# A change to a kernel

A Trainium2 kernel in raw Bass. Each change is traced through the code before it is run; then its result is given, and at the end why.

## The inputs

From the reference program:

~~~python
D_MODEL = 2048
BATCH = 1
SEQ = 256
DEPTH = 2
CHUNK = 64
Q_BLOCK = 128
N_A = DEPTH // 2
N_B = DEPTH - N_A
PLE_DIM = 256
RMS_EPS = 1e-6
NEG_INF = -1e30
SB_HEAD_DIM = 128
SB_HEADS = D_MODEL // SB_HEAD_DIM
SB_WIDTH = SB_HEADS * SB_HEAD_DIM
QK_NOPE_DIM = 128
QK_ROPE_DIM = 64
V_HEAD_DIM = 128
MLA_HEADS = D_MODEL // V_HEAD_DIM
Q_LORA_RANK = D_MODEL // 4
KV_LORA_RANK = D_MODEL // 4
MLA_WIDTH = MLA_HEADS * V_HEAD_DIM
QK_HEAD_DIM = QK_NOPE_DIM + QK_ROPE_DIM
ROPE_THETA = 10000.0
DEPTH_2 = 1
N_META = 16
MIX_WIDTH = D_MODEL
GLA_WIDTH = MIX_WIDTH // 2
POOL_WIDTH = MIX_WIDTH - GLA_WIDTH
GLA_HEADS = 4
GLA_DV = GLA_WIDTH // GLA_HEADS
GLA_DK = GLA_DV // 2
GLA_KW = GLA_HEADS * GLA_DK
GATE_RANK = 16
GATE_TAU = 16.0
POOL_WINDOWS = (2, 4, 8, 16)
POOL_GROUPS = len(POOL_WINDOWS)
POOL_GC = POOL_WIDTH // POOL_GROUPS
D_FF = 4 * D_MODEL
EPS = 1e-6
D_IN = 2 * GLA_KW + 2 * GLA_WIDTH + GATE_RANK + POOL_WIDTH
_drawn_inputs = setup_inputs
def setup_inputs(seed=0):
    out = dict(first_inputs(seed))
    for name, value in second_inputs(seed + 1).items():
        if name != "x":
            out[name + "_2"] = value
    return out
def setup_inputs(seed=0):
    import zlib
    import numpy as np
    out = dict(_drawn_inputs(seed))
    spreads = {}
    factors = {'norm1_w_2': 5.315,
     'gate_b_2': 6.104,
     'gla_norm_w_2': 8.0,
     'norm2_w_2': 14.298,
     'final_norm_w_2': 7.708,
     'pool_scale_2': 3.217}
    for name, (base, spread) in spreads.items():
        noise = np.random.default_rng([zlib.crc32(name.encode()), seed]).standard_normal(out[name].shape)
        drawn = base * np.exp(spread * noise) if base else spread * noise
        out[name] = __import__('jax').numpy.asarray(drawn.astype(out[name].dtype))
    for name, factor in factors.items():
        out[name] = (out[name] * factor).astype(out[name].dtype)
    return out
~~~

## The kernel

This version passes the check below. Parts that the changes do not touch are left out, as marked.

~~~python
from contextlib import ExitStack
import numpy as np
import concourse.bass as bass
from concourse import mybir
F32 = mybir.dt.float32
F32R = mybir.dt.float32r
ALU = mybir.AluOpType
ACT = mybir.ActivationFunctionType
AX = mybir.AxisListType.X
P = 128
SEQ = 256
TT = SEQ // P
D = 2048
KT = D // P
CH = 512
# ... lines 16 to 21 left out
ROPE = 64
LORA = 512
LK = LORA // P
QHEAD = HD + ROPE
CHUNK = 64
META = 16
GLA_H = 4
DK = 128
DV = 256
GKW = GLA_H * DK
GRANK = 16
TAU = 16.0
WINDOWS = (2, 4, 8, 16)
PGC = 256
# ... lines 36 to 43 stand in the diff
UNIT = 1024
KVC = (LORA + ROPE) // 2
LEN = SEQ + META
LPAD = 2 * META + SEQ
# ... lines 48 to 53 left out
def plan():
    deep = KT // 2
    st = [
# ... lines 57 to 64 left out
        Stage("q2", "w_in_2", 1, deep, 2, CH), Stage("k2", "w_in_2", 2, 4, 4, PGC), Stage("v2", "w_in_2", 4, 4, 4, PGC),
        Stage("pu", "w_in_2", 4, 4, 4, PGC), Stage("r2", "w_in_2", 2, deep, 2, CH),
        Stage("pool", "pool_w_2", 2, 1, 4, PGC), Stage("out2", "w_out_2", 4, deep, 2, CH),
# ... lines 68 to 72 left out
        s.u0, s.c0 = u, c
# ... lines 74 to 76 left out
def join(*hooks):
    return {u: [f for h in hooks for f in h.get(u, [])] for u in sorted({u for h in hooks for u in h})}
# ... lines 79 to 106 left out
def build(nc, w, const, out):
    S, units = plan()
    table, where = constants()
    ctx = ExitStack()
    with ctx:
# ... lines 112 to 119 left out
        KB = 1024
# ... lines 121 to 125 left out
        nat = sb("nat", [P, TT, D], F32, nat_at)
# ... lines 127 to 141 left out
        x5hi, x5lo = bT[:, :, 0, :], bT[:, :, 1, :]
# ... lines 143 to 185 left out
        turn = sb("turn", [P, TT, 2, ROPE // 2], F32, r4 + 9 * KB)
        kraw = sb("kraw", [P, TT, 2, ROPE], F32, r4)
        vC = sb("vC", [P, TT, GLA_H * DV], F32, r0)
        kend = sb("kend", [P, TT, GKW], F32, r0 + 8 * KB)
# ... lines 190 to 192 left out
        kvM = sb("kvM", [P, DK + DV], F32, r0 + 29 * KB)
        vT = sb("vT", [P, 2 * GLA_H, LEN], F32, nat_at)
# ... lines 195 to 203 left out
        x4hi, x4lo = lhi_all[:, :, 2 * META:], llo_all[:, :, 2 * META:]
# ... lines 205 to 226 left out
        tp = [ctx.enter_context(nc.psum_tensor(f"tp{p}", [P, CH], F32)) for p in range(2)]
        xb = [ctx.enter_context(nc.psum_tensor(f"xb{p}", [P, CH], F32)) for p in range(2)]
# ... lines 229 to 233 left out
        GC = {"pre0": 0, "pre1": 16, "kv": 32, "norm1": 48, "norm2": 64, "kvl": 80, "ql": 84, "gla": 88, "pool": 90}
        RS = {"pre0": 0, "post": 1, "pre1": 2, "kvl": 3, "ql": 4, "norm1": 5, "norm2": 0, "final": 1, "norm2_sq": 3}
        sems = {}
        def sem(name):
            if name not in sems:
                sems[name] = ctx.enter_context(nc.semaphore(name))
            return sems[name]
# ... lines 241 to 243 left out
        evac_act, evac_dve = sem("evac_act"), sem("evac_dve")
        tp_full, tp_hi, tp_done = sem("tp_full"), sem("tp_hi"), sem("tp_done")
        x_done = sem("x_done")
# ... lines 247 to 254 stand in the diff
            for f in range(fs) if isinstance(fs, int) else fs:
                BATCH[name, f] = (n_all, n_split)
                n_all += 1
# ... lines 258 to 269 left out
        def norm_at(u):
            for name, key in (("ckv", "kv"), ("cq", "pre1")):
                if S[name].u0 <= u < S[name].u0 + S[name].chunks * S[name].units:
                    return GC[key] + (u - S[name].u0) % S[name].units * 2
            if S["attb"].u0 <= u < S["attb"].u0 + S["attb"].units:
                query, uu = slot_units((u - S["attb"].u0) // 6)[(u - S["attb"].u0) % 6]
                return None if query else GC["pre1"] + uu * 2
# ... lines 277 to 284 left out
        def unit_source(s, j, uu):
            if s.name == "pool":
                return w["pool_w_2"][0, 2 * j:2 * j + 2].rearrange("g (k p) n -> p (g k) n", p=P)
            base = {"uv2": 2 * CH, "v": 2 * D, "g": 3 * D, "q2": 0, "k2": GKW, "v2": V0,
                    "r2": V0 + GLA_H * DV, "pu": V0 + 2 * GLA_H * DV + GRANK}.get(s.name, 0)
# ... lines 290 to 310 left out
        def _(sp):
            def load(s, j, uu, r=0):
                u = s.u0 + j * s.units + uu if isinstance(j, int) else s.u0 + uu
                if u >= RING or not isinstance(r, int):
                    sp.wait_ge(lo_done, u - RING + 1 + r)
                dst = raw[:, u % RING, 0:s.kt * s.cols].rearrange("p (k n) -> p k n", k=s.kt)
                sp.dma_start(dst, unit_source(s, j, uu)).then_inc(raw_full[u % RING], 16)
# ... lines 318 to 322 left out
            sp.dma_start(tab[:, 0:P], const[:, 0:P]).then_inc(sem("ident_in"), 16)
            def norm_rows(name, i, key, n, done):
                src = w[name] if i is None else w[name][i]
                sp.dma_start(gains[GC[key]:GC[key] + n, 0:P], src.rearrange("(a b) -> a b", b=P)).then_inc(sem(done), 16)
            norm_rows("norm_pre", 0, "pre0", 16, "pre0_rows_in")
            rows = [("norm_pre", 1, "pre1", 16), ("kv_norm", None, "kv", 16),
                    ("norm1_w_2", 0, "norm1", 16), ("norm2_w_2", 0, "norm2", 16), ("kv_latent_norm", None, "kvl", 4),
                    ("q_latent_norm", 0, "ql", 4), ("gla_norm_w_2", 0, "gla", 2), ("pool_scale_2", 0, "pool", 8)]
            s = S["qk"]
            for uu in range(s.units):
                if uu == 0:
                    c = slice(0, 2 * P)
                    sp.dma_start(x[:, :, c], x_rows(w["x"][0])[:, :, c]).then_inc(sem("x_first_in"), 16)
                if uu == NCH + 2:
                    for l in range(2):
                        sp.dma_start(psrc[:, l], x_rows(w["p"][l, 0])).then_inc(sem(f"p_in{l}"), 16)
                load(s, 0, uu)
                if uu < NCH:
                    c = slice(uu * CH if uu else 2 * P, (uu + 1) * CH)
                    sp.dma_start(x[:, :, c], x_rows(w["x"][0])[:, :, c]).then_inc(sem(f"x_in{uu}"), 16)
            for name, i, key, n in rows:
                norm_rows(name, i, key, n, "gain_rows_in")
            sp.dma_start(tab[:, P:], const[:, P:]).then_inc(sem("tab_in"), 16)
            s = S["qk"]
            with sp.Fori(1, s.chunks) as j:
# ... lines 348 to 352 left out
            sp.wait_ge(sem("attA_o"), HEADS // 2)
            sp.dma_start(gains[:, :], w["norm_post"][0:1, :].to_broadcast((P, D))).then_inc(sem("post_in0"), 16)
# ... lines 355 to 358 left out
            for c in range(SLOTS):
                for query, uu in slot_units(c):
                    sp.wait_ge(lo_done, u - RING + 1)
                    if query:
                        src = w["w_uq"][0, uu * 2 * P:(uu + 1) * 2 * P, (c + 1) * 2 * QHEAD:(c + 2) * 2 * QHEAD]
                    else:
                        src = w["w_in_b"][0, uu * 2 * P:(uu + 1) * 2 * P, LORA + c // 2 * CH:LORA + (c // 2 + 1) * CH]
                    cols = 2 * QHEAD if query else CH
                    sp.dma_start(raw[:, u % RING, 0:2 * cols].rearrange("p (k n) -> p k n", k=2),
                                 src.rearrange("(k p) n -> p k n", p=P)).then_inc(raw_full[u % RING], 16)
                    u += 1
            stage("out_b", 0, 1)
            sp.wait_ge(sem("attB_o"), HEADS // 2)
            sp.dma_start(gains[:, :], w["norm_post"][1:2, :].to_broadcast((P, D))).then_inc(sem("post_in1"), 16)
# ... lines 373 to 375 left out
            sp.wait_ge(evac_dve, S["out_b"].c0 + 4)
            sp.dma_start(metax[0:META, :], w["meta_tokens_2"]).then_inc(sem("meta_in"), 16)
            latents = w["w_in_2"][0, :, V0 + 2 * GLA_H * DV:V0 + 2 * GLA_H * DV + GRANK].rearrange("(k p) n -> p k n", p=P)
            for j in (1, 2):
                stage("gate1", j, j + 1)
                half = slice((j - 1) * (KT // 2), j * (KT // 2))
# ... lines 382 to 388 stand in the diff
            for name in ("k2", "v2", "pu", "r2", "pool"):
                stage(name)
            sp.wait_ge(sem("gla_rs"), 1)
            sp.dma_start(gains[:, :], w["final_norm_w_2"].rearrange("(a b) -> a b", a=1).to_broadcast((P, D))).then_inc(sem("final_in"), 16)
            stage("out2")
# ... lines 394 to 396 left out
            for t in range(TT):
                for name, done, j in (("final_dve", 1, 2), ("final_act", 1, 0), ("final_dve", 2, 3), ("final_act", 2, 1)):
                    sp.wait_ge(sem(name), 2 * t + done)
                    c = slice(j * CH, (j + 1) * CH)
                    sp.dma_start(out[0, t * P:(t + 1) * P, c], nat[:, t, c]).then_inc(sem("stored"), 16)
            sp.wait_ge(sem("stored"), 16 * TT * NCH)
        @block.tensor
        def _(pe):
            b = [0]
            def product(s, j, hi, lo, r=0, rc=0, hooks={}, need=None, banks=None, behind=1, free=None):
                u, c = s.u0 + j * s.units, s.c0 + j
                bank = banks or acc[c % 2]
                if free:
                    free()
                elif c >= 2:
                    pe.wait_ge(evac_act, c - behind + rc)
                    pe.wait_ge(evac_dve, c - behind + rc)
                for uu in range(s.units):
                    for hook in hooks.get(uu, []):
                        hook()
                    if need:
                        operands(need, uu)
                    unit(u + uu, bank, hi, lo, uu * s.kt, s.kt, s.cols, uu == 0, uu == s.units - 1, r)
            def operands(name, uu):
                if name == "mixed" and uu >= 4:
                    pe.wait_ge(sem("pool_split"), uu - 3)
                elif (name, uu // 2) in MOVED:
                    pe.wait_ge(sem("split_lo"), MOVED.index((name, uu // 2)) + 1)
                else:
                    pe.wait_ge(tp_done, BATCH[name, uu][0] + 1)
# ... lines 427 to 439 left out
            def batch(parts, r=0):
                n = b[0]
                b[0] += 1
                if n >= 2:
                    pe.wait_ge(tp_done, n - 1 + r)
                for src, k, o in parts:
                    mm = pe.transpose(tp[n % 2][:, o:o + k], src, ident[0:k, 0:k])
                mm.then_inc(tp_full, 1)
            def pair(src, f):
                batch([(src[:, t, (2 * f + i) * P:(2 * f + i + 1) * P], P, i * SEQ + t * P) for i in range(2) for t in range(TT)])
# ... lines 450 to 453 left out
            def ready(name, f):
# ... lines 455 to 457 left out
                elif name in X_DONE:
                    pe.wait_ge(x_done, X_DONE[name] + j + 1)
                elif name == "mixed":
                    evacuated(S["r2"].c0 + j)
                elif name == "x5":
                    pe.wait_ge(evac_dve, S["out2"].c0 + j + 1)
                else:
                    evacuated(S["g"].c0 + j if name == "ogA" else gate_chunk_at(j))
            def turn(name, f):
                ready(name, f)
                assert BATCH[name, f][0] == b[0], (name, f)
                pair(x if name.startswith("x") else nat, f)
            def turns(name, plan):
                return {uu: [lambda f=f: turn(name, f) for f in fs] for uu, fs in plan.items()}
            def turn_part(name, f, c, par=None):
                evacuated(c)
                assert BATCH[name, f][0] == b[0], (name, f)
# ... lines 475 to 478 left out
            X_DONE = {"x1": 0, "x2": 4, "x3": 8, "x4": 12}
# ... lines 480 to 492 left out
            turn("x0", 0)
# ... lines 494 to 500 left out
            def columns_of(q, r=0, need=None, hooks={}):
                for uu in range(s.units):
                    for hook in hooks.get(uu, []):
                        hook()
                    if need:
                        pe.wait_ge(tp_done, BATCH[need, uu][0] + 1)
# ... lines 507 to 537 left out
            pe.wait_ge(tp_done, b[0])
# ... lines 539 to 550 left out
            def logits(c):
                if c == 0:
                    pe.wait_ge(sem("tab_in"), 16)
                    pe.wait_ge(tp_done, b[0])
# ... lines 555 to 599 left out
            for j in range(4):
                hooks = attention_of(3 + j)
                if j == 3:
                    hooks = join(hooks, {6: [lambda: pe.wait_ge(sem("attA_o"), HEADS // 2)]}, turns("ogA", OG_EARLY))
# ... lines 604 to 632 left out
            product(S["cq"], 0, ahi, alo, hooks=join({4: [kv_scaled]}, turns_staged("ckv", {5: [0, 1]}, c + 1, c), {7: [turn_k_rope]}))
            pe.wait_ge(tp_done, BATCH["ckv", 1][0] + 1)
# ... lines 635 to 652 left out
            for j in range(2):
                product(s, j, kvhi, kvlo)
# ... lines 655 to 696 left out
            pe.wait_ge(tp_done, b[0])
            for uu in range(s.units):
                query_unit(s.u0 + uu, uu, (*acc[s.c0 % 2], tp[0]))
            for j in range(2):
                product(S["uv2"], j, kvhi, kvlo)
            u = S["attb"].u0
            for c in range(SLOTS):
                more = c + 1 < SLOTS
                for k, (query, uu) in enumerate(slot_units(c)):
# ... lines 706 to 711 left out
                    if not more and k == 2:
                        for f in range(2):
                            turn("ogB", f)
# ... lines 715 to 728 left out
            post(1, "ogB", "x3", "x4")
            def turn_rs():
# ... lines 731 to 733 left out
                pe.wait_ge(tp_done, n - 1)
                ones = const_of("ones")
                pe.matmul(tp[n % 2][:, 0:META], ones[0:META, :], diagM[0:META, :], start=True, stop=True)
                for t in range(TT):
                    mm = pe.matmul(tp[n % 2][:, META + t * P:META + (t + 1) * P], ones, diag[:, t, :], start=True, stop=True)
# ... lines 739 to 745 stand in the diff
                    pe.matmul(xb[0][0:2 * GRANK, 0:LEN], gwT[:, kt, :], lhi[:, kt, :], start=kt == 0, stop=False)
                    mm = pe.matmul(xb[0][0:2 * GRANK, 0:LEN], gwT[:, kt, :], llo[:, kt, :], start=False, stop=kt == KT - 1)
                mm.then_inc(sem("latents"), 1)
            def gate_logits():
                pe.wait_ge(tp_done, b[0])
                pe.wait_ge(sem("gate_in"), 48)
# ... lines 752 to 778 left out
            def turn_decayed_queries(f):
                evacuated(S["q2"].c0)
                pe.wait_ge(sem("eG"), 8)
                batch([(stg[:, 0, t, (2 * f + i) * P:(2 * f + i + 1) * P], P, i * SEQ + t * P) for i in range(2) for t in range(TT)])
            def turn_keys(t):
                pe.wait_ge(sem("kend"), 1)
                batch([(kendT[:, h, t * P:(t + 1) * P], P, h * P) for h in range(GLA_H)])
            def turn_values(h):
                pe.wait_ge(evac_dve, S["v2"].c0 + h + 1)
                pe.wait_ge(sem("vT"), h + 1)
                batch([(vT[:, 2 * h + i, META + t * P:META + (t + 1) * P], P, t * DV + i * P) for t in range(TT) for i in range(2)])
            def turn_meta_rows():
                pe.wait_ge(sem("kend"), 2)
                pe.wait_ge(sem("vM"), 1)
                batch([(mT[:, i].rearrange("p h m -> p (h m)"), P, i * P) for i in range(3)])
            def columns(name, j, hooks={}):
# ... lines 795 to 800 left out
                for uu in range(s.units):
                    for hook in hooks.get(uu, []):
# ... lines 803 to 806 left out
                    for k in range(s.kt):
                        kt = uu * s.kt + k
                        for i in range(2):
                            o, wc = acc[c % 2][i][:, 0:LEN], slice(k * PGC + i * P, k * PGC + (i + 1) * P)
                            pe.matmul(o, whi[:, slot, wc], lhi[:, kt, :], start=first and k == 0, stop=False)
# ... lines 812 to 818 stand in the diff
            columns("v2", 0, {2: [sums_to_end]})
            columns("v2", 1, {1: [lambda f=f: turn_decayed_queries(f) for f in range(2)], 3: [lambda t=t: turn_keys(t) for t in range(TT)]})
            columns("v2", 2, {2: [lambda h=h: turn_values(h) for h in range(2)]})
            columns("v2", 3, {2: [lambda: turn_values(2)]})
            def head_in(h):
                dk, dv = slice(h * DK, (h + 1) * DK), slice(h * DV, (h + 1) * DV)
                if h == 0:
                    pe.wait_ge(tp_done, b[0])
# ... lines 827 to 832 left out
                pe.matmul(xb[0][:, 0:DV], kend[0:64, 0, dk], vC[0:64, 0, dv], start=True, stop=True)
                pe.matmul(xb[1][:, 0:DV], kend[64:P, 0, dk], vC[64:P, 0, dv], start=True, stop=True)
                pe.matmul(xb[0][:, DV:2 * DV], kend[0:64, 1, dk], vC[0:64, 1, dv], start=True, stop=True).then_inc(sem("gla_ds"), 1)
                if h == 0:
                    evacuated(S["v2"].c0 + 3)
                    for i, o in enumerate(meta_out):
                        rows = slice(i * 2 * META, i * 2 * META + META)
                        mm = pe.matmul(o, kvM[rows, 0:DK], kvM[rows, DK:], start=True, stop=True)
# ... lines 841 to 858 left out
            product(S["r2"], 0, x4hi, x4lo)
            def heads_out():
                pe.wait_ge(sem("gla_o"), GLA_H)
            product(S["r2"], 1, x4hi, x4lo, hooks=join({6: [heads_out]}, turns("mixed", MIXED_EARLY)))
# ... lines 863 to 883 left out
            for f in (2, 3):
                turn("mixed", f)
            for j in range(4):
                product(S["out2"], j, ahi, alo, need=None if j else "mixed", hooks={})
            def up(q, j):
# ... lines 889 to 892 left out
                elif j == 0:
                    evacuated(S["out2"].c0 + 2)
                elif j == 1:
                    pe.wait_ge(tp_done, b[0])
                    pe.wait_ge(sem("norm_ssum"), NORMS.index("norm2") + 1)
                    if q:
                        pe.wait_ge(sem("down_x0"), 4 * q)
                        pe.wait_ge(sem("up_z"), 4 * (n - 2))
                    else:
                        evacuated(S["out2"].c0 + 3)
                else:
# ... lines 904 to 911 stand in the diff
                    pe.wait_ge(lo_done, u + 1)
                    for two in ((0, 1), (2, 3)):
                        if first_x and first and two[0]:
                            pe.wait_ge(sem("norm2_squares"), 1)
                        for k in range(s.kt):
# ... lines 917 to 921 left out
                            for ct in two:
                                mm = pe.matmul(banks[ct][:, 0:SEQ], wlo[:, slot, wc[ct]], x5hi[:, kt, :], start=False, stop=end)
# ... lines 924 to 926 left out
            for q in range(DFF // D):
# ... lines 928 to 930 left out
                for j in range(4 if q < DFF // D - 1 else 3):
# ... lines 932 to 936 left out
                    product(s, j, ahi, alo, free=bank_out,
# ... lines 938 to 958 left out
        def _(act):
            ptr = [0]
            def split_to(target, r=0):
                for u in range(ptr[0], target):
# ... lines 963 to 968 left out
                    if cols == 2 * QHEAD:
                        for src, hi, _ in query_parts(u % RING):
                            m = act.activation(hi, src, ACT.Copy)
# ... lines 972 to 980 left out
            def along(s, j, hooks={}, r=0):
                for uu in range(s.units):
                    split_to(min(s.u0 + j * s.units + uu + 4, units), r)
                    for hook in hooks.get(uu, []):
                        hook()
            def his(name, dst, gain, plan):
                return {uu: [lambda f=f: hi_batch(name, f, dst, gain) for f in fs] for uu, fs in plan.items()}
            def hi_mixed(f):
                n = BATCH["mixed", f][0]
                act.wait_ge(tp_full, n + 1)
                src = tp[n % 2][:, :].rearrange("p (i t) -> p i t", i=2)
                for i in range(2):
                    g = GC["gla"] + i
                    m = act.activation(ahi[:, 2 * f + i, :], src[:, i, :], ACT.Copy, scale=gcol[:, g:g + 1])
# ... lines 995 to 999 left out
            def hi_batch(name, f, dst, gain=None, at=None):
                n, k = BATCH[name, f][0], f if at is None else at
                act.wait_ge(tp_full, n + 1)
                src = tp[n % 2][:, :].rearrange("p (i t) -> p i t", i=2)
                if gain is None:
                    m = act.activation(dst[:, 2 * k:2 * k + 2, :], src, ACT.Copy)
                else:
                    for i in range(2):
                        m = act.activation(dst[:, 2 * k + i, :], src[:, i, :], ACT.Copy, scale=gcol[:, gain + 2 * k + i:gain + 2 * k + i + 1])
                m.then_inc(tp_hi, 1)
            def bands_moved(name, c, q, par):
                if q == 0:
                    act.wait_ge(sem("flipped"), FLIPPED.index((name, c)) + 1)
                    if MOVED.index((name, c)):
                        act.wait_ge(sem("split_lo"), MOVED.index((name, c)))
                blocks = stg[:, par].rearrange("p t (f j b) -> p t f j b", f=QT, j=P // BLK)
                for i in range(P // BLK):
                    m = act.activation(mov[q * BLK:(q + 1) * BLK, :, i], blocks[i * BLK:(i + 1) * BLK, :, :, q, :], ACT.Copy)
                m.then_inc(sem("moved"), 1)
            def hi_moved(name, c, dst, gain=None):
                act.wait_ge(sem("moved"), P // BLK * (MOVED.index((name, c)) + 1))
                src = mov[:, :].rearrange("p t i f b -> p f (t i) b")
                to = dst[:, QT * c:QT * (c + 1), :].rearrange("p f (i b) -> p f i b", b=BLK)
                if gain is None:
                    m = act.activation(to, src, ACT.Copy)
                else:
                    for k in range(QT):
                        g = gain + QT * c + k
                        m = act.activation(to[:, k], src[:, k], ACT.Copy, scale=gcol[:, g:g + 1])
                m.then_inc(sem("split_hi"), 1)
# ... lines 1030 to 1038 left out
            def sqrt_of(norm, n=TT, width=D):
                act.wait_ge(sem("norm_ssum"), NORMS.index(norm) + 1)
# ... lines 1041 to 1046 left out
            act.wait_ge(tp_done, 1)
# ... lines 1048 to 1160 left out
            def post(layer, y, x1, x2, gain, norms):
# ... lines 1162 to 1189 left out
                for j in range(4):
                    c, p = s.c0 + j, (s.c0 + j) % 2
                    def last_squares(j=j):
                        act.wait_ge(x_done, 8 * layer + 4 + j)
# ... lines 1194 to 1201 left out
            def x_norm(layer, norms, junk=None):
                act.wait_ge(x_done, 8 * layer + 8)
                squares(norms, 3, x, junk)
                sqrt_of(norms)
            post(0, "ogA", "x1", "x2", None, "pre1")
# ... lines 1207 to 1213 left out
            along(s, 0, join(his("x2", ahi, None, LAST), {5: [lambda: x_norm(0, "pre1")]}))
# ... lines 1215 to 1217 left out
            along(s, 1)
# ... lines 1219 to 1226 left out
            along(s, 0, his("ckv", kvhi, GC["kvl"], {5: [0, 1]}))
# ... lines 1228 to 1231 left out
            for j in range(s.chunks):
# ... lines 1233 to 1236 left out
                along(s, j)
                if j == 1:
                    for f in range(2):
                        hi_batch("cq", f, cqhi, GC["ql"])
            def values_out(name, j, at, hooks={}):
                s = S[name]
                along(s, j, hooks)
# ... lines 1244 to 1269 left out
            along(S["uq"], 0)
# ... lines 1271 to 1302 left out
                    act.wait_ge(unit_used, u)
                    silu_out(acc[1], 0, "pre1")
            post(1, "ogB", "x3", "x4", GC["norm1"], "norm1")
            def queries_norm():
# ... lines 1307 to 1313 stand in the diff
            soft = [stg[:, 1, t, :] for t in range(TT)] + [msc[0:META, :]]
            def gate_abs():
                for t in range(TT + 1):
                    act.wait_ge(sem("graw"), t + 1)
# ... lines 1318 to 1342 left out
            def columns(name, j, dst, hooks={}):
                s = S[name]
                along(s, j, hooks)
# ... lines 1346 to 1349 left out
            for j, hooks in enumerate(({2: [exps_to_end]}, {}, {}, {})):
                columns("v2", j, vT[:, 2 * j, :], hooks)
            def head_out(h):
                act.wait_ge(sem("gla_out"), h + 1)
                act.activation(nat[:, :, h * DV:(h + 1) * DV], tp[1][:, :].rearrange("p (t d) -> p t d", t=TT), ACT.Copy).then_inc(sem("gla_o"), 1)
# ... lines 1355 to 1357 left out
                for t in range(TT):
# ... lines 1359 to 1361 left out
                    act.activation(msc[:, 0:DV], nat[:, t, h * DV:(h + 1) * DV], ACT.Square,
# ... lines 1363 to 1373 left out
            for j in range(2):
                p = (s.c0 + j) % 2
                along(s, j, join({0: [lambda: hi_pooled(3)]}, his_mixed(MIXED_EARLY)) if j else
                      {2 * g + 1: [lambda g=g: hi_pooled(g)] for g in range(3)})
                ended(s, j)
                for t in range(TT):
                    m = act.activation(stg[:, p, t, :], acc[p][t][:, :], ACT.Silu, scale=rs[:, RS["norm1"], t:t + 1])
                m.then_inc(evac_act, 1)
            s = S["pool"]
            for j in range(2):
                c = s.c0 + j
                split_to(s.u0 + j + 1 + 3)
                for g in range(2):
# ... lines 1387 to 1390 left out
                    for i in range(2):
                        n = GC["pool"] + 4 * j + 2 * g + i
# ... lines 1393 to 1408 left out
            s = S["out2"]
            for j in range(4):
                def last_squares(j=j):
                    act.wait_ge(evac_dve, s.c0 + j)
                    squares("norm2", j - 1, x)
                along(s, j, join({4: [last_squares]}, {6: [lambda j=j: hi_moved("x5", j - 1, x5hi, GC["norm2"])]}) if j else {2 * i + g: [lambda i=i, g=g: hi_pool(i, g)] for i in range(2) for g in range(2)})
                added(s, j)
            def x5_norm():
                act.wait_ge(evac_dve, S["out2"].c0 + 4)
                squares("norm2", 3, x, acc[(S["out2"].c0 + 3) % 2][0])
                sqrt_of("norm2")
# ... lines 1420 to 1424 left out
                return {1: [lambda: up_hi(n, 0), lambda: up_hi(n, 1)]}
            for q in range(DFF // D):
                s = S[f"up{q}"]
                for j in range(4):
# ... lines 1429 to 1435 stand in the diff
                    along(s, j, hooks)
                    n = 4 * q + j
                    if n >= 2:
# ... lines 1439 to 1446 left out
                for j in range(4):
                    along(s, j, {} if j else up_his(4 * q + 3))
# ... lines 1449 to 1452 left out
            for t in range(TT):
# ... lines 1454 to 1460 left out
                for j in range(2):
                    c = slice(j * CH, (j + 1) * CH)
                    act.wait_ge(sem("final_g"), 2 * j + t + 1)
                    scaled(nat[:, t, c], nat[:, t, c], "final", t).then_inc(sem("final_act"), 1)
        @block.vector
        def _(dve):
            ptr = [0]
            def split_to(target, r=0):
                for u in range(ptr[0], target):
# ... lines 1470 to 1473 left out
                    if cols == 2 * QHEAD:
                        for src, hi, lo in query_parts(u % RING):
                            m = dve.tensor_tensor(lo, src, hi.bitcast(F32), ALU.subtract)
# ... lines 1477 to 1487 left out
            def along(s, j, hooks={}, r=0, ahead={}):
                for uu in range(s.units):
                    for hook in ahead.get(uu, []):
                        hook()
                    split_to(min(s.u0 + j * s.units + uu + 4, units), r)
                    for hook in hooks.get(uu, []):
                        hook()
            def los(name, hi, lo, gain, plan):
                return {uu: [lambda f=f: lo_batch(name, f, hi, lo, gain) for f in fs] for uu, fs in plan.items()}
# ... lines 1497 to 1502 left out
            def lo_batch(name, f, hi, lo, gain=None):
                n, k = BATCH[name, f]
# ... lines 1505 to 1513 left out
                m.then_inc(tp_done, 1)
            def flipped(src, c, par):
                for t in range(TT):
# ... lines 1517 to 1523 stand in the diff
                    m = dve.transpose(mov[q * BLK:(q + 1) * BLK, :, i],
                                      src[i * BLK:(i + 1) * BLK, :, c * CH:(c + 1) * CH].rearrange("p t (f j b) -> p t f j b", f=QT, j=P // BLK)[:, :, :, q, :])
                m.then_inc(sem("moved"), 1)
            def moves(name, c):
                return {1 + q: [lambda q=q: blocks_turned(name, c, q)] for q in range(P // BLK)}
            def lo_moved(name, c, hi, lo, gain=None):
                dve.wait_ge(sem("split_hi"), MOVED.index((name, c)) + 1)
                src = mov[:, :].rearrange("p t i f b -> p f (t i) b")
                from_hi, to = (a[:, QT * c:QT * (c + 1), :].rearrange("p f (i b) -> p f i b", b=BLK) for a in (hi, lo))
                if gain is None:
                    m = dve.tensor_tensor(to, src, from_hi.bitcast(F32), ALU.subtract)
                else:
                    for k in range(QT):
                        g = gain + QT * c + k
                        m = dve.scalar_tensor_tensor(out=to[:, k], in0=src[:, k], scalar=gcol[:, g:g + 1], in1=from_hi[:, k].bitcast(F32),
                                                     op0=ALU.mult, op1=ALU.subtract)
                m.then_inc(sem("split_lo"), 1)
            def copy_batch(name, f, dst, r=0):
                n = BATCH[name, f][0]
                dve.wait_ge(tp_full, n + 1 + r)
                dve.tensor_copy(dst, bank(n)).then_inc(tp_done, 1)
            def scaled(dst, src, norm, t):
                return dve.tensor_scalar(dst, src, rs[:, RS[norm], t:t + 1], None, ALU.mult)
# ... lines 1547 to 1549 left out
            def inverse_root(norm):
                dve.wait_ge(sem("norm_root"), NORMS.index(norm) + 1)
# ... lines 1552 to 1559 left out
            def norms_out(name, a, b_):
                n = BATCH[name, 0][0]
                dve.wait_ge(tp_full, n + 1)
                dve.tensor_copy(gcol[:, a:b_], tp[n % 2][:, a:b_]).then_inc(tp_done, 1)
            norms_out("gcol", 0, 16)
            dve.wait_ge(tp_done, 1)
            for f in range(3):
                lo_batch("x0", f, mhi, mlo, GC["pre0"])
# ... lines 1568 to 1575 left out
            for uu in range(1, s.units):
                if uu < 6:
                    lo_batch("x0", uu + 2, mhi, mlo, GC["pre0"])
                else:
                    n, k = BATCH["p", uu - 6]
                    dve.wait_ge(tp_hi, k + 1)
                    dve.tensor_tensor(plo[:, uu - 6], bank(n), phi[:, uu - 6].bitcast(F32), ALU.subtract).then_inc(tp_done, 1)
# ... lines 1583 to 1601 left out
            def qk_chunk(q, i=None):
                r = 0 if i is None else i * (2 * s.units)
                along(s, q, {7: [rs_row_out]} if q == 1 else {3: [lambda: qk_scaled(q - 1, i)]} if q else {}, r)
# ... lines 1605 to 1664 left out
            def gated(c, p, j, outputs_done, n):
# ... lines 1666 to 1668 left out
                dve.tensor_tensor(nat[:, :, cols], nat[:, :, cols], stg[:, p, :, :], ALU.mult).then_inc(evac_dve, 1)
# ... lines 1670 to 1674 left out
            def meta_in():
                n, k = BATCH["meta", 0]
                dve.wait_ge(tp_full, n + 1)
                dve.tensor_tensor(scaledM[:, :, :], tp[n % 2][:, 0:KT * META].rearrange("p (k m) -> p k m", m=META),
                                  gcol[:, GC["norm1"]:GC["norm1"] + KT][:, :, None].to_broadcast((P, KT, META)), ALU.mult).then_inc(sem("meta_scaled"), 1)
                dve.wait_ge(tp_hi, k + 1)
                dve.tensor_tensor(llo[:, :, 0:META], scaledM[:, :, :], lhi[:, :, 0:META].bitcast(F32), ALU.subtract).then_inc(tp_done, 1)
# ... lines 1682 to 1689 left out
            def post(layer, y, x1, x2, gain, norms):
                s = S[f"out_{'ab'[layer]}"]
                for j in range(4):
# ... lines 1693 to 1698 left out
                    dve.tensor_tensor(nat[:, 1, cols], acc[p][1][:, :], gains[:, cols], ALU.mult).then_inc(sem("post_gained"), 1)
                    dve.wait_ge(sem("post_squared"), 4 * layer + j + 1)
                    dve.tensor_tensor(nat[:, 0, cols], acc[p][0][:, :], gains[:, cols], ALU.mult).then_inc(evac_dve, 1)
# ... lines 1702 to 1716 left out
                dve.wait_ge(x_done, 8 * layer + 4)
                flipped(x, 3, 1)
                s = S[f"gate{layer}"]
                for j in range(4):
# ... lines 1721 to 1729 left out
                    dve.tensor_tensor(x[:, :, cols], x[:, :, cols], pp[:, :, cols], ALU.add).then_inc(x_done, 1)
# ... lines 1731 to 1771 left out
            def k_rope_out():
# ... lines 1773 to 1779 left out
                m.then_inc(tp_done, 1)
            along(s, 0, join(los("ckv", kvhi, kvlo, GC["kvl"], {5: [0, 1]}), {2: [roped_keys], 7: [k_rope_out]}))
# ... lines 1782 to 1787 left out
            for j in range(s.chunks):
# ... lines 1789 to 1794 left out
                along(s, j)
                if j == 1:
                    for f in range(2):
                        lo_batch("cq", f, cqhi, cqlo, GC["ql"])
            def values_out(name, j, at, hooks={}):
                s = S[name]
                along(s, j, hooks)
# ... lines 1802 to 1833 left out
            def outputs_over_sums(c):
# ... lines 1835 to 1837 left out
                dve.tensor_tensor(nat[:, :, c * 2 * HD:(c + 1) * 2 * HD].rearrange("p t (i d) -> p i t d", i=2),
# ... lines 1839 to 1843 left out
            along(S["uq"], 0)
# ... lines 1845 to 1869 left out
            post(1, "ogB", "x3", "x4", GC["norm1"], "norm1")
            def queries_norm():
                norm_of("norm1")
                dve.wait_ge(sem("norm1_rs"), 1)
                dve.wait_ge(sem("metan_rs"), 1)
                for t in range(TT):
                    scaled(diag[:, t, :], ident, "norm1", t)
                dve.tensor_scalar(diagM[0:META, :], ident[0:META, 0:META], rsM, None, ALU.mult).then_inc(sem("rs_diag"), 1)
            def rs_out():
                n = BATCH["rsb", 0][0]
# ... lines 1880 to 1886 stand in the diff
                dve.wait_ge(sem("latents"), 1)
                dve.wait_ge(sem("latents_one"), 1)
                dve.wait_ge(tp_done, BATCH["rsb", 0][0] + 1)
                rows = slice(0, 2 * GRANK)
                dve.tensor_tensor(glrT[rows, :], xb[0][rows, 0:LEN], rsB[rows, :], ALU.mult).then_inc(sem("latents_out"), 1)
            def log_gates():
                for t in range(TT + 1):
                    src = (tp[0], tp[1], xb[1][0:META, :])[t][:, :]
# ... lines 1895 to 1897 left out
                    dve.scalar_tensor_tensor(out=dst, in0=src, scalar=0.0, in1=soft, op0=ALU.min, op1=ALU.subtract).then_inc(sem("logg"), 1)
            def columns(name, j, first, second, done, hooks={}):
                s = S[name]
                c = s.c0 + j
                along(s, j, hooks)
# ... lines 1903 to 1912 left out
            def keys_to_end():
                dve.wait_ge(sem("eG"), 9)
                dve.tensor_tensor(kendT[:, :, :], kendT[:, :, :], kT[:, :, META:], ALU.mult).then_inc(sem("kend"), 1)
                dve.wait_ge(sem("meta_zero"), 1)
                dve.tensor_tensor(mT[:, 0, :, 0:META], kT[:, :, 0:META], eM[:, :, :], ALU.mult).then_inc(sem("kend"), 1)
            def decayed_queries_out(f):
                dve.wait_ge(sem("q_zero"), 1)
                n = BATCH["qdec", f][0]
                dve.wait_ge(tp_full, n + 1)
                heads = slice(2 * f, 2 * f + 2)
                src = tp[n % 2][:, :].rearrange("p (i t q) -> p i t q", i=2, t=TT)
                decayed = eG[:, heads, :].rearrange("p i (t q) -> p i t q", t=TT)
                for half in range(2):
                    q = slice(half * CHUNK, (half + 1) * CHUNK)
                    m = dve.scalar_tensor_tensor(out=q4[:, heads, :, 3 * half, :], in0=src[:, :, :, q], scalar=DK ** -0.5, in1=decayed[:, :, :, q],
                                                 op0=ALU.mult, op1=ALU.mult)
                m.then_inc(tp_done, 1)
            def turned_out(name, f, dst):
                n = BATCH[name, f][0]
                dve.wait_ge(tp_full, n + 1)
                dve.tensor_copy(dst, tp[n % 2][:, 0:dst.shape[-1] * (TT if len(dst.shape) > 2 else 1)].rearrange("p (t d) -> p t d", t=TT)
                                if len(dst.shape) > 2 else tp[n % 2][:, 0:dst.shape[-1]]).then_inc(tp_done, 1)
            def values_turned(h):
                turned_out("vT", h, vC[:, :, h * DV:(h + 1) * DV])
            columns("k2", 0, kT[:, 0, :], kT[:, 1, :], sem("kT"), {0: [latents_out]})
            columns("k2", 1, kT[:, 2, :], kT[:, 3, :], sem("kT"), {0: [log_gates]})
            for j, hooks in enumerate(({1: [keys_from_start], 3: [keys_to_end]},
                                       {1: [lambda f=f: decayed_queries_out(f) for f in range(2)],
                                        3: [lambda t=t: turned_out("kend", t, kend[:, t, :]) for t in range(TT)]},
                                       {2: [lambda h=h: values_turned(h) for h in range(2)]}, {2: [lambda: values_turned(2)]})):
                columns("v2", j, vT[:, 2 * j, :], vT[:, 2 * j + 1, :], sem("vT"), hooks)
            dve.wait_ge(sem("vT"), GLA_H)
            dve.tensor_copy(mT[:, 1:3, :, 0:META].rearrange("p i h m -> p h i m"),
                            vT[:, :, 0:META].rearrange("p (h i) m -> p h i m", i=2)).then_inc(sem("vM"), 1)
            def head_in(h):
# ... lines 1948 to 1960 left out
                for n, (src, half) in enumerate(((xb[0], 0), (xb[1], 0), (xb[0], 1))):
                    if n:
                        dve.wait_ge(sem("gla_step"), 2 * h + n)
                    m = dve.scalar_tensor_tensor(out=st[:, n, :], in0=st[:, n - 1, :] if n else metas[:, h, :], scalar=decay[:, h, n:n + 1],
                                                 in1=src[:, half * DV:(half + 1) * DV], op0=ALU.mult, op1=ALU.add)
# ... lines 1966 to 1970 left out
            def heads_gated(j):
                c, p = S["r2"].c0 + j, (S["r2"].c0 + j) % 2
                dve.wait_ge(evac_act, c + 1)
                for t in range(TT):
                    for i in range(2):
                        h = 2 * j + i
                        o = nat[:, t, h * DV:(h + 1) * DV]
# ... lines 1978 to 1980 left out
            mixed_gain = lambda f, i: GC["gla"] + i
# ... lines 1982 to 2003 left out
            for j, hooks in enumerate(({1: [lambda: values_turned(3), lambda: turned_out("kvM", 0, kvM[:, :])], 2: [lambda: head_in(0)]},
# ... lines 2005 to 2007 left out
            along(S["r2"], 0, {0: [lambda: pooled(0)], 2: [lambda: lo_pooled(0), lambda: pooled(1)],
                               4: [lambda: lo_pooled(1), lambda: pooled(2)], 6: [lambda: lo_pooled(2), lambda: pooled(3)]})
            along(S["r2"], 1, join({0: [lambda: lo_pooled(3)], 1: [lambda: heads_gated(0)]},
                                   los("mixed", ahi, alo, mixed_gain, MIXED_EARLY)))
            heads_gated(1)
            s = S["pool"]
            for j in range(2):
                c = s.c0 + j
                for g in range(2):
# ... lines 2017 to 2020 left out
                    for i in range(2):
                        n, z = GC["pool"] + 4 * j + 2 * g + i, zP[j][:, 2 * g + i, :]
# ... lines 2023 to 2027 left out
            for f in (2, 3):
                lo_batch("mixed", f, ahi, alo, mixed_gain)
# ... lines 2030 to 2034 left out
            def added(s, j):
# ... lines 2036 to 2038 left out
                x0, x1 = (x[:, t, j * CH:(j + 1) * CH] for t in range(TT))
                dve.tensor_tensor(x0, x0, stg[:, p, 0, :], ALU.add)
                dve.tensor_tensor(x1, x1, acc[p][1][:, :], ALU.add).then_inc(evac_dve, 1)
            for j in range(4):
# ... lines 2043 to 2048 stand in the diff
                dve.tensor_tensor(alo[:, kt:kt + 2, :], zT[:, n % 2, 2 * i:2 * i + 2, :], ahi[:, kt:kt + 2, :].bitcast(F32),
                                  ALU.subtract).then_inc(sem("mlp_lo"), 1)
            def up_los(n):
                return {1: [lambda: up_lo(n, 0), lambda: up_lo(n, 1)]}
            def norm2_squared():
                norm_of("norm2")
                dve.wait_ge(sem("norm2_rs"), 1)
                dve.tensor_tensor(rs[:, RS["norm2_sq"], 0:TT], rs[:, RS["norm2"], 0:TT], rs[:, RS["norm2"], 0:TT],
                                  ALU.mult).then_inc(sem("norm2_sq"), 1)
            for q in range(DFF // D):
                s = S[f"up{q}"]
                for j in range(4):
                    n = 4 * q + j
# ... lines 2062 to 2068 stand in the diff
                        dve.tensor_tensor(zT[:, n % 2, ct, :], zT[:, n % 2, ct, :], bk[:, 0:SEQ], ALU.add).then_inc(sem("up_z"), 1)
                        if ct % 2:
                            z = zT[:, n % 2, ct - 1:ct + 1, :]
                            dve.wait_ge(sem("up_z"), 4 * n + ct + 1)
                            dve.scalar_tensor_tensor(out=z, in0=z, scalar=0.0, in1=z, op0=ALU.max, op1=ALU.mult).then_inc(sem("up_h"), 1)
                s = S[f"down{q}"]
                for j in range(4 if q < DFF // D - 1 else 3):
                    along(s, j, {} if j else up_los(4 * q + 3))
# ... lines 2077 to 2082 left out
                    if q == DFF // D - 1:
# ... lines 2084 to 2086 left out
                        for t in range(TT):
                            dve.tensor_tensor(nat[:, t, c], x[:, t, c], gains[:, c], ALU.mult).then_inc(sem("final_g"), 1)
            along(s, 3)
            c2, c3 = slice(2 * CH, 3 * CH), slice(3 * CH, 4 * CH)
            sq[0] += 6
            for t in range(TT):
# ... lines 2093 to 2106 left out
                scaled(nat[:, t, c2], nat[:, t, c2], "final", t).then_inc(sem("final_dve"), 1)
                dve.wait_ge(sem("last_x"), t + 1)
                dve.scalar_tensor_tensor(out=nat[:, t, c3], in0=x[:, t, c3], scalar=rs[:, RS["final"], t:t + 1], in1=gains[:, c3],
                                         op0=ALU.mult, op1=ALU.mult).then_inc(sem("final_dve"), 1)
        @block.gpsimd
        def _(pool):
# ... lines 2113 to 2117 left out
            pool.wait_ge(x_done, 16)
# ... lines 2119 to 2145 left out
~~~

## The check

Each version is built for the chip and then run in the instruction-level simulator with its race detector on. The run must end, and the outputs must be finite and agree with the reference within bounds. A version can fail by a data race, a semaphore race, a deadlock, NaN or inf, wrong values, a read of memory that it has not written, or a refusal by the build. The simulator fills memory that was never written with NaN and refuses most reads of bytes that still belong to an earlier tile. The race detector takes semaphore waits and drains, with what follows from them, as order. Queue order serves between TensorE's matmuls and transposes, except in the row-tile case below; on another engine it does not order a compute instruction's write after an earlier compute instruction's read, whatever the distance. It also counts as data races, when nothing orders them, two engines on one PSUM bank and 32-partition quadrant, reads included; two matmuls from different row tiles of one tiling mode into one bank and quadrant; and two Pool instructions in which different Q7 cores both read or both write the same 16 partitions, the cores being counted from each operand's start partition. A wait on an engine's compute instruction covers its earlier compute instructions. Most reads of SBUF or PSUM bytes last written under another tensor's name are refused, padding included.

## Change 1, to the kernel above

~~~diff
--- before.py
+++ after.py
@@ -36,8 +36,8 @@
 DFF = 4 * D
 LAST = {4: [6, 7]}
 BLK = 32
-FLIPPED = [("x1", 3), ("x3", 3)]
-MOVED = [(name, c) for name, cs in (("x1", [3]), ("x2", [0, 1, 2]), ("x3", [3]), ("x4", [0, 1, 2]), ("x5", [0, 1, 2])) for c in cs]
+FLIPPED = [("x1", 3), ("x3", 3), ("x4", 3), ("x5", 3)]
+MOVED = [(name, c) for name, cs in (("x1", [3]), ("x2", [0, 1, 2]), ("x3", [3]), ("x4", [0, 1, 2, 3]), ("x5", [0, 1, 2, 3])) for c in cs]
 X1_LATE = {1: [4, 5]}
 OG_EARLY, OG_LATE = {6: [0, 1]}, {0: [2, 3], 2: [4, 5], 4: [6, 7]}
 MIXED_EARLY = {7: [0, 1]}
@@ -247,8 +247,8 @@
         NORMS = ("pre0", "post0", "pre1", "kvl", "ql", "post1", "norm1", "norm2")
         order = [("gcol", 1), ("x0", 8), ("p", 2), ("norms", 1), ("ogA", 8), ("x1", 6), ("x2", [6, 7]), ("ckv", 2), ("kr", 1),
                  ("cq", 2), ("ogB", 8), ("x3", 6), ("meta", 1),
-                 ("x4", [6, 7]), ("rsb", 1), ("qdec", 2), ("kend", 2),
-                 ("vT", 4), ("kvM", 1), ("mixed", 4), ("x5", [6, 7])]
+                 ("rsb", 1), ("qdec", 2), ("kend", 2),
+                 ("vT", 4), ("kvM", 1), ("mixed", 4)]
         whole = ("gcol", "norms", "kr", "rsb", "qdec", "kend", "vT", "kvM")
         BATCH, n_all, n_split = {}, 0, 0
         for name, fs in order:
@@ -382,7 +382,7 @@
                 sp.dma_start(graw[:, half, :], latents[:, half, :]).then_inc(sem("latents_in"), 16)
             stage("gate1", 3)
             stage("q2")
-            sp.wait_ge(x_done, 16)
+            sp.wait_ge(sem("split_lo"), MOVED.index(("x4", 3)) + 1)
             for i in range(2):
                 sp.dma_start(gw2[i * GRANK:(i + 1) * GRANK, :], w["gate_w2_2"][0]).then_inc(sem("gate_in"), 16)
             sp.dma_start(gw2[2 * GRANK:2 * GRANK + 1, :], w["gate_b_2"]).then_inc(sem("gate_in"), 16)
@@ -739,7 +739,7 @@
                 mm.then_inc(tp_full, 1)
             pe.wait_ge(tp_done, BATCH["meta", 0][0] + 1)
             def latents():
-                pe.wait_ge(tp_done, BATCH["x4", 7][0] + 1)
+                pe.wait_ge(sem("split_lo"), MOVED.index(("x4", 3)) + 1)
                 pe.wait_ge(sem("norm1_rs"), 1)
                 pe.wait_ge(sem("latents_lo"), 1)
                 for kt in range(KT):
@@ -812,7 +812,7 @@
                             pe.matmul(o, whi[:, slot, wc], llo[:, kt, :], start=False, stop=False)
                             mm = pe.matmul(o, wlo[:, slot, wc], lhi[:, kt, :], start=False, stop=last and k == s.kt - 1)
                     mm.then_inc(unit_used, 1)
-            product(S["q2"], 0, x4hi, x4lo, need="x4", hooks=join(turns("x4", LAST), {7: [turn_rs]}))
+            product(S["q2"], 0, x4hi, x4lo, need="x4", hooks={7: [turn_rs]})
             latents()
             columns("k2", 0, {1: [gate_logits]})
             columns("k2", 1, {3: [sums_from_start]})
@@ -904,8 +904,6 @@
                     pe.wait_ge(sem("up_z"), 4 * (n - 1))
                 for uu in range(s.units):
                     if first_x:
-                        for f in LAST.get(uu, []):
-                            turn("x5", f)
                         operands("x5", uu)
                     u = s.u0 + j * s.units + uu
                     slot, first, last = u % RING, uu == 0, uu == s.units - 1
@@ -1307,7 +1305,8 @@
                 x_norm(1, "norm1", xb[1])
                 act.wait_ge(sem("norm1_rs"), 1)
             s = S["q2"]
-            along(s, 0, join(his("x4", x4hi, GC["norm1"], LAST), {5: [queries_norm]}))
+            along(s, 0, join({q: [lambda q=q: bands_moved("x4", 3, q, 1)] for q in range(2)},
+                             {3: [lambda: hi_moved("x4", 3, x4hi, GC["norm1"])], 5: [queries_norm]}))
             ended(s, 0)
             act.wait_ge(evac_dve, s.c0)
             scaled(stg[:, 0, 0, :], acc[s.c0 % 2][0][:, :], "norm1", 0).then_inc(evac_act, 1)
@@ -1429,7 +1428,8 @@
                     if j:
                         hooks = up_his(4 * q + j - 1)
                     else:
-                        hooks = {} if q else join(his("x5", x5hi, GC["norm2"], LAST), {4: [x5_norm]})
+                        hooks = {} if q else join({q: [lambda q=q: bands_moved("x5", 3, q, 1)] for q in range(2)},
+                                                      {3: [lambda: hi_moved("x5", 3, x5hi, GC["norm2"])], 4: [x5_norm]})
                     if not q and not j:
                         act.wait_ge(sem("squares"), sq[0])
                         act.activation(warm[:, 0:1], eps_col, ACT.Copy).then_inc(sem("norm2_squares"), 1)
@@ -1517,7 +1517,7 @@
                     m = dve.transpose(stg[:, par, t, :], src[:, t, c * CH:(c + 1) * CH])
                 m.then_inc(sem("flipped"), 1)
             def blocks_turned(name, c, q):
-                src = nat if name == "ogA" else x
+                src = nat if name.startswith("og") else x
                 if q == 0:
                     dve.wait_ge(x_done if name != "x5" else evac_dve, {"x2": 5, "x4": 13, "x5": S["out2"].c0 + 1}[name] + c)
                 for i in range(P // BLK):
@@ -1880,7 +1880,10 @@
                 dve.wait_ge(tp_full, n + 1)
                 dve.tensor_copy(rsB[:, :], tp[n % 2][:, 0:LEN]).then_inc(tp_done, 1)
             s = S["q2"]
-            along(s, 0, join(los("x4", x4hi, x4lo, GC["norm1"], LAST), {5: [queries_norm], 7: [rs_out]}))
+            dve.wait_ge(x_done, 16)
+            flipped(x, 3, 1)
+            along(s, 0, join({q - 1: [lambda q=q: blocks_turned("x4", 3, q)] for q in (2, 3)},
+                             {3: [lambda: lo_moved("x4", 3, x4hi, x4lo, GC["norm1"])], 5: [queries_norm], 7: [rs_out]}))
             ended(s, 0)
             scaled(stg[:, 0, 1, :], acc[s.c0 % 2][1][:, :], "norm1", 1).then_inc(evac_dve, 1)
             def latents_out():
@@ -2043,6 +2046,8 @@
                 along(S["out2"], j, join(moves("x5", j - 1), {6: [lambda j=j: lo_moved("x5", j - 1, x5hi, x5lo, GC["norm2"])]}) if j else
                       {2 * i + g: [lambda i=i, g=g: lo_pool(i, g)] for i in range(2) for g in range(2)})
                 added(S["out2"], j)
+            dve.wait_ge(evac_dve, S["out2"].c0 + 4)
+            flipped(x, 3, 1)
             def up_lo(n, i):
                 dve.wait_ge(sem("mlp_hi"), 2 * n + i + 1)
                 kt = 4 * (n % 4) + 2 * i
@@ -2062,7 +2067,8 @@
                     if j:
                         hooks = up_los(n - 1)
                     else:
-                        hooks = {} if q else join(los("x5", x5hi, x5lo, GC["norm2"], LAST), {4: [norm2_squared]})
+                        hooks = {} if q else join({q - 1: [lambda q=q: blocks_turned("x5", 3, q)] for q in (2, 3)},
+                                                      {3: [lambda: lo_moved("x5", 3, x5hi, x5lo, GC["norm2"])], 4: [norm2_squared]})
                     along(s, j, hooks)
                     for ct, bk in enumerate(up_banks(q, j)):
                         dve.wait_ge(sem("up_half"), 4 * n + ct + 1)
~~~

### Trace

1. Hunks in order.
 - `FLIPPED` gains ("x4",3) and ("x5",3); `MOVED` gains the same, 13 entries.
 - `order` loses two x4 and two x5 batches (tp banks, `tp_full`, `tp_hi`, `tp_done`).
 - SP's wait before the `gw2` loads goes from `x_done` 16 to `split_lo`.
 - `latents()` on PE waits `split_lo` in place of `tp_done`.
 - The q2 product loses the x4 turns and keeps `turn_rs` at 7.
 - `up` loses the x5 turns.
 - ACT in q2 and in up0 j=0: `bands_moved` q=0,1 at units 0,1, and `hi_moved` at 3 (`stg[:,1]`, `mov`, x4hi/x5hi).
 - `blocks_turned` picks its source by `startswith("og")`.
 - DVE in q2 and up0: a wait, `flipped(x,3,1)`, `blocks_turned` q=2,3 at units 1,2, and `lo_moved` at 3.

2. Indices. `MOVED`: x1 is 0, x2 is 1–3, x3 is 4, x4 is 5–8, x5 is 9–12. (x4,3) gives `split_lo` 9, `split_hi` 9 and `moved` 4·9=36; (x5,3) gives 13, 13 and 52. x5 chunk 0 moves from index 8 to 9, and every user computes it through `MOVED.index`. `FLIPPED` gives 3 and 4. Each new entry raises `moved` by two from ACT and two from DVE, so 32+4=36 and 48+4=52 agree.

3. Can `moved` be met by other increments? The wait for 36 needs all four of its round. The next round's increments come only after `lo_moved` of this one, which waits `split_hi` from the `hi_moved` behind that wait. The new round's DVE increments likewise come after `lo_moved` of (x4,2), hence after the ACT wait for 32. No surplus increment can arrive.

4. Batch numbers. Two fewer batches precede rsb, so n%2 is unchanged for rsb, qdec, kend, vT, kvM and mixed. The x4 batches were split ones, so mixed's k falls by two while ACT gives two fewer `tp_hi`. `turn_rs` waits `tp_done` n-1; meta is now batch n-1 and was already waited for in full. PE's `wait_ge(tp_done, b[0])` in up j=1 now counts only through mixed; x5 puts nothing more in tp. No count goes astray.

5. `operands("x4", uu)`: for uu=6,7, uu//2=3 is now in `MOVED`, so PE waits `split_lo` 9; x5 gives 13. The removed `BATCH["x4",7]` lookup in `latents` is replaced, and no printed line looks up x4 or x5 in `BATCH` with a literal key. The `his`/`los` helpers still serve x2.

6. Is x ready for the transposes? `blocks_turned` waits only when q==0, and the new calls use q=2,3. The line above `along`, `dve.wait_ge(x_done, 16)`, covers the x4 case; for x5 it is `dve.wait_ge(evac_dve, S["out2"].c0 + 4)`. `src` is x for both names. The chunk-3 adds carry the last such increments, so the data is complete.

7. Is `mov` free? Its last readers are ACT `hi_moved` and DVE `lo_moved` of chunk 2. On DVE the queue does not order a write after an earlier read. The `x_done` 16 increment is issued after `lo_moved(x4,2)` if that hook sits in the gate's `along` (its line is left out); x5's is printed: hook 6 of out2 j=3, then `added`, whose increment is the fourth. Waiting on it covers the earlier `lo_moved`, which had waited for ACT's `split_hi`. ACT at q==0 waits `split_lo` 8 or 12 itself. Closed on both engines for x5, and for x4 as far as printed.

8. Is `stg[:,1]` free for `flipped`? In out2, ACT fills `stg[:,p,0,:]` and DVE's x0 add reads it before the increment that is waited on. Later ACT writes: `soft = stg[:,1,t]` in `gate_abs` waits `graw`, produced by PE after `latents()`, which waits `split_lo` 9, which follows `split_hi`, which follows the bands on ACT. For up0, any stg or zT write behind a PE product is behind `split_lo` 13. ACT's same-engine write after read is therefore ordered through PE.

9. Does the layout agree? `flipped` gives stg[32i+a, t, f·128+32q+b] = x[32i+b, t, f·128+32q+a]; the band copy puts that at mov[32q+a, t, i, f, b]. `blocks_turned` transposes the same 32×32 block from x directly to mov[32q.., :, i]. Both halves hold one meaning, and `hi_moved` reads "p f (t i) b" with gains GC+12..15. ACT's copy changes start partition and DVE's transpose stays in 32-blocks; both take SBUF operands.

10. Can it deadlock? First trip, q2 unit 0: ACT waits `flipped` 3; DVE issues `flipped` ahead of `along`. Units 1,2: DVE moves q=2,3, ACT q=1. Unit 3: both run `split_to(u0+7)`, units up to u0+6, all inside q2's eight. ACT `hi_moved` finds 36, DVE `lo_moved` finds 9. SP's new wait stands before the k2 loads; DVE first needs k2's unit u0+8 at uu=5, `split_to(u0+9)`, after `split_lo` 9. PE stops at uu=6 at most, having consumed units that any ring slot for u0+6 could depend on. Up0: the same order; `x5_norm` and `norm2_squared` at 4 come after both moves. No cycle.

11. Lost waits. The removed PE turn waited `x_done` 16 (and `evac_dve` c0+4) at uu 4. PE now gets both through `split_lo` at uu 6; between them it only issues products into its accumulator. The old `tp_full` ordered x4hi's writes after gate1's matmuls; now the chunk-3 add, behind the gate's evacuation, does. For x4hi the writes touch tiles 12–15, which the q2 product reads only at uu 6,7.

12. Overlays. SP's changed wait suggests `gw2` shares bytes with `mov` or `stg`; `split_lo` 9 covers `mov`'s two readers and the bands. Pool keeps `pool.wait_ge(x_done, 16)`, and what it writes next and where `mov` lies are left out. If its targets shared `mov`'s bytes, a race would follow; the printed lines do not show that. `diag` and `diagM` are written at hook 5 after `norm1_rs`, issued behind `lo_moved`.

13. Weighing. No fault follows from the printed lines: counters, parity, layout, waits and progress agree. The riskiest new access is the DVE and ACT write of `mov` for chunk 3, closed by `dve.wait_ge(x_done, 16)` / `evac_dve` c0+4 and by the `split_lo` wait in `bands_moved`. The residue is Pool's unprinted work after `x_done` 16, which would show as a data race. The forecast is a pass.

Verdict before the run: it passes the check (chance of passing: 77 in 100).

### Result

The version passed the check. It also gave the right result on a Trainium2 chip.

## Why change 1 passed

A near version failed with a data race:

~~~text
RaceCondition: Single-core race (core 0)
WRITE(gw2_135) without proper synchronization with prior op WRITE(mov_76) which is Activation instruction #856, but this WRITE is only synchronized with Activation instructions through #855. The current op is SDMA packets on HWDGE queue of SP (qSPDynamicHW) engines 0,1,2,3,4,5,6,7,8,9,10,11,12,13,14,15 (#383 on engine 0).
Prior Instruction I-14798 : ACT Activation wait:S[split_lo]>=8 out=[dt.float32@mov_76_set:[[1024, 32], [512, 2], [1, 128]]] in=[dt.float32@stg_60_set+1024:[[2048, 32], [128, 8], [1, 32]], 0, 1, 0] func=ActivationFunctionType.Copy 
[cut]
~~~

From that version to this one:

~~~diff
--- before.py
+++ after.py
@@ -383,5 +383,5 @@
             stage("gate1", 3)
             stage("q2")
-            sp.wait_ge(x_done, 16)
+            sp.wait_ge(sem("split_lo"), MOVED.index(("x4", 3)) + 1)
             for i in range(2):
                 sp.dma_start(gw2[i * GRANK:(i + 1) * GRANK, :], w["gate_w2_2"][0]).then_inc(sem("gate_in"), 16)
~~~

The easiest place to break was SP's load of `gw2`. The message shows it writing bytes that `mov` also holds; the addresses are left out. Before the change `mov` carried only chunks 0 to 2 of x4, and `sp.wait_ge(x_done, 16)` stood ahead of the load and passed. The change adds a fourth round on `mov`, and it starts only after x is complete: DVE issues `dve.wait_ge(x_done, 16)` and then `flipped`, and ACT waits for that.

The near version kept the old wait. Its message pairs the `gw2` write with an ACT Copy into `mov` that waits `split_lo>=8`. That is `bands_moved("x4", 3, 0, 1)`, since `MOVED.index(("x4", 3))` is 8; offset 1024 in `stg` is half 1. SP was ordered only through ACT #855, and this is #856.

Here SP waits for `split_lo` 9. That increment ends `lo_moved`, which waited for `split_hi` 9 from `hi_moved`, which waited for `moved` 36: all four band steps, two on ACT and two on DVE. So every write and read of `mov` in the round precedes the load. The deciding rule, that a semaphore wait with what follows from it counts as order, is the checker's; the message shows its lack. The near version on a chip: not run.

The trace in hindsight. The forecast was right. Step 12 reached the deciding line: `split_lo` 9 covers `mov`'s two readers and the bands. That `gw2` shares bytes with `mov` or `stg` was inferred there from the changed wait; the near version's message confirms `mov`. Step 13 ranked the chunk-3 write of `mov` as riskiest rather than the load that follows it.

Among the steps resting on left-out lines: 7 (where `lo_moved("x4", 2, …)` sits), 8 (who increments `graw`), 10 (the value of `RING`) and 12 (Pool's work after `x_done` 16). The pass settles Pool's open doubt for the simulator: no race was reported, and the ring produced no deadlock.

To carry over. When a change adds a later round of use to a scratch buffer, find each tensor laid over the same bytes whose first write is to come after that round, and check that its first writer waits on the end of the new round, not on an event that now comes before it.
